# A change to a kernel

A Trainium2 kernel in raw Bass. Each change is traced through the code before it is run; then its result is given, and at the end why.

## The inputs

From the reference program:

~~~python
D_MODEL = 1024
BATCH = 1
SEQ = 256
DEPTH = 2
CHUNK = 64
D_PLE = 256
N_EVEN = (DEPTH + 1) // 2
N_ODD = DEPTH // 2
D_FF = 2816
A_HEADS = 8
A_KV_HEADS = 2
A_GROUP = A_HEADS // A_KV_HEADS
A_HEAD_DIM = 64
A_WIDTH = A_HEADS * A_HEAD_DIM
A_KV_WIDTH = A_KV_HEADS * A_HEAD_DIM
A_WINDOW = 128
A_PREV_CHUNKS = A_WINDOW // CHUNK
B_WIDTH = 512
B_BLOCKS = 8
B_BLOCK = B_WIDTH // B_BLOCKS
B_CONV = 4
RG_C = 8.0
AB_PROJ = A_WIDTH + 2 * A_KV_WIDTH + 2 * B_WIDTH
C_HEADS = 8
C_HEAD_DIM = 128
C_WIDTH = C_HEADS * C_HEAD_DIM
C_CONV = 4
C_PROJ = 4 * C_WIDTH + 2 * C_HEADS
DN_ALPHA = (2.0 * DEPTH) ** 0.25
DN_BETA = (8.0 * DEPTH) ** -0.25
LN_EPS = 1e-5
NORM_EPS = 1e-6
NEG = -1e30
GRID_W = 64
CTX_LEN = 256
HEAD_DIM = 64
A_GROUP_2 = A_HEADS // A_KV_HEADS
B_HEADS = 8
NA_ROWS = 8
NA_COLS = 16
Q_BLOCK = 128
ROPE_THETA = 10000.0
MLA_HEADS = 16
MLA_Q_LORA = 768
MLA_KV_LORA = 256
MLA_NOPE_DIM = 64
MLA_ROPE_DIM = 32
MLA_V_DIM = 64
CONV_WIDTH = 3
N_MOD = 6
EPS = 1e-6
def setup_inputs(seed=0):
    out = dict(first_inputs(seed))
    for name, value in second_inputs(seed + 1).items():
        if name != "x":
            out[name + "_2"] = value
    return out
def setup_inputs(seed=0):
    import zlib
    import numpy as np
    out = dict(_drawn_inputs(seed))
    spreads = {}
    factors = {'ple_bg': 8.0,
     'a_sinks': 8.0,
     'b_conv_b': 5.25,
     'b_ba': 8.0,
     'b_bx': 8.0,
     'c_norm_g': 8.0,
     'ctx_2': 5.83,
     'l0_q_gain_2': 8.0,
     'l0_k_gain_2': 8.0,
     'l0_rpb_2': 27.446,
     'l0_ln1_b_2': 2.795,
     'l0_conv_b_2': 8.0,
     'l0_ln2_b_2': 2.795,
     'l1_cq_gain_2': 8.0,
     'l1_ckv_gain_2': 8.0,
     'l1_w_uq_2': 5.629,
     'l1_ln1_b_2': 2.929,
     'l1_conv_b_2': 36.611,
     'l1_ln2_b_2': 2.867}
    for name, (base, spread) in spreads.items():
        noise = np.random.default_rng([zlib.crc32(name.encode()), seed]).standard_normal(out[name].shape)
        drawn = base * np.exp(spread * noise) if base else spread * noise
        out[name] = jnp.asarray(drawn.astype(out[name].dtype))
    for name, factor in factors.items():
        out[name] = (out[name] * factor).astype(out[name].dtype)
    return out
~~~

## The kernel

This version passes the check below. Parts that the changes do not touch are left out, as marked.

~~~python
from contextlib import ExitStack
import numpy as np
import concourse.bass as bass
from concourse import mybir
F32 = mybir.dt.float32
F32R = mybir.dt.float32r
ACT = mybir.ActivationFunctionType
ALU = mybir.AluOpType
AX = mybir.AxisListType
P = 128
D = 1024
KC = D // P
T = 256
F = 2816
NT = F // P
NPAIR = NT // 2
CH = 64
SLOT = 2048
# ... lines 19 to 22 left out
MLA_H, NOPE, ROPE = 16, 64, 32
# ... lines 24 to 63 left out
RING = 5
# ... lines 65 to 79 left out
FREED = []
FIRST = {}
# ... lines 82 to 85 left out
TILES = []
# ... lines 87 to 91 left out
def _plan():
# ... lines 93 to 164 left out
    first, last, both = TILE0["c_k"], TILE0["c_out"] + 8, TILE0["l0"]
# ... lines 166 to 170 left out
LNS = ["ffn1_0", "ab", "ffn2_0", "ffn1_1", "c", "ffn2_1", "l0_1x", "l0_1c", "l0_2x", "l0_2c", "l1_1", "l1_2"]
Z0 = {"ffn1_0": 0, "ab": 8, "ffn2_0": 16, "ffn1_1": 24, "c": 32, "ffn2_1": 40, "l0_1x": 48, "l0_1c": 56, "l0_2": 64,
      "l1_1": 80, "l1_2": 88}
LN_HALF = {"l0_1c": 1, "l0_2c": 1}
LN_BANKS = {"l0_1c": (0, 1), "l0_2x": (0, 1)}
# ... lines 176 to 186 stand in the diff
    def __init__(self, sem, names):
        self.sem, self.names, self.done = sem, list(names), 0
    def __call__(self, name):
        assert self.names[self.done] == name, (self.names[self.done], name)
        self.done += 1
        return self.sem, 1
    def at(self, name):
        return self.sem, self.names.index(name) + 1
    def end(self):
        return self.sem, len(self.names)
def build_program(nc, wstream, params, consts, xin, cin, pin, wab, out):
    with ExitStack() as top:
        pe, act, dve, pool, sp = nc.tensor, nc.scalar, nc.vector, nc.gpsimd, nc.sync
        sem = lambda name: top.enter_context(nc.semaphore(name))
        place = [-(-nc.sbuf_base // 32) * 32]
        def put(name, shape, dtype=F32, over=None):
            size = 4 * int(np.prod(shape))
            if over is None:
                at = place[0]
                place[0] += -(-size // 32) * 32
                assert place[0] <= nc.sbuf_usable_end, (name, place[0], nc.sbuf_usable_end)
            else:
                base, off = over
                at, room = spots[base]
                assert off + size <= room, (name, off, size, room)
                at += off
            spots[name] = (at, size)
            return nc.alloc_sbuf_tensor_at(name, [P] + list(shape), dtype, offset=at)
        spots = {}
        ring = put("ring", [RING, SLOT])
        XH = put("XH", [8192])
        X, H = put("X", [2, KC, T], over=("XH", 0)), put("H", [2, KC, T], over=("XH", 16384))
        xc = put("xc", [2, KC, 2, T], F32R, ("XH", 0))
        xc_whole = put("xc_whole", [2, KC, 2, T], over=("XH", 0))
        Z = put("Z", [2, KC, T])
        big = put("big", [17408])
# ... lines 223 to 232 left out
        MOD = put("MOD", [2, 48, 2])
        rstd = put("rstd", [2 * T])
        lnv = put("lnv", [2 * T])
        hsc = put("hsc", [3, 4, T])
        hT, sg, cg = (put(n, [4, T], over=("hsc", 4096 * i)) for i, n in enumerate(("hT", "sg", "cg")))
# ... lines 238 to 247 left out
        ps = top.enter_context(nc.psum_tensor("ps", [P, 8, 512], F32))
# ... lines 249 to 254 left out
        row = lambda b: ps[:, b, 0:T]
# ... lines 256 to 258 left out
        slot_loaded = [sem(f"slot_loaded{i}") for i in range(RING)]
        rows_written = [sem(f"rows_written{i}") for i in range(4)]
        high_part, low_part = sem("high_part_done"), sem("low_part_done")
        proj_done, raw_done = sem("proj_tile_done"), sem("raw_tile_done")
        gate_up_done, down_done = sem("gate_up_done"), sem("down_done")
        ada_done, ada_copied = sem("ada_slot_done"), sem("ada_copied")
        x_high, x_low = sem("x_high_done"), sem("x_low_done")
        silu_done, hidden_done = sem("silu_done"), sem("hidden_done")
        hidden_high, hidden_low = sem("hidden_high_done"), sem("hidden_low_done")
        conv_mid, conv_side = sem("conv_mid_done"), sem("conv_side_done")
        z_scaled, z_done, x_done = sem("z_scaled"), sem("z_done"), sem("x_done")
# ... lines 270 to 276 stand in the diff
        scored, maxed, exped, normed = (sem("att_" + n) for n in ("scored", "maxed", "exped", "normed"))
        transposed, p_copied, valued, o_copied = (sem("att_" + n) for n in ("transposed", "p_copied", "valued", "o_copied"))
        sp_v, sp_a = sem("softplus_vector"), sem("softplus_scalar")
        in_order_v, in_order_a = sem("vector_in_order"), sem("scalar_in_order")
        count_v, count_a = [0], [0]
        signal = {"wl": low_part, "pj": proj_done, "gu": gate_up_done, "dn": down_done, "ada": ada_done,
                  "raw": raw_done, "scored": scored}
# ... lines 284 to 291 left out
        def slot(n):
            return ring[:, n % RING, :]
        def loaded(n):
            return slot_loaded[n % RING], 16 * (n // RING + 1)
        def tile_of(i):
            n, down, half = TILES[i]
# ... lines 298 to 300 left out
        def parts_of(i):
            hi, lo = (fwh, fwl) if TILE0["l0"] <= i < TILE0["l1"] else (wh, wl)
            return hi[:, BUF[i], :, :], lo[:, BUF[i], :, :]
        def act_high(i):
            act.wait_ge(*loaded(TILES[i][0]))
# ... lines 306 to 308 left out
            act.activation(parts_of(i)[0], tile_of(i), ACT.Copy).then_inc(high_part, 1)
        def dve_low(i):
            hi, lo = parts_of(i)
# ... lines 312 to 323 left out
        def x_split(name):
            return x_low, 4 * (XSPLITS.index(name) + 1)
# ... lines 326 to 347 left out
        def x_parts(name):
            return 4 * XSPLITS.index(name)
# ... lines 350 to 408 left out
        def ln_half(name):
            return LN_HALF.get(name, 0)
        def ln_banks(name):
            return LN_BANKS.get(name, (4, 5))
        def ln_scratch(name):
            if LNS.index(name) < 6:
                return H[:, 1, 0:4, :], H[:, 0, :, :]
            return ln_sum[:, :, :], ln_sq[:, :, :]
        def ln_cols(name, c):
# ... lines 418 to 428 stand in the diff
            for q in range(4):
                pe.wait_ge(z_paired, 4 * LNS.index(name) + q + 1)
                mm = pe.matmul(row(ln_banks(name)[0]), mean, ln_scratch(name)[0][:, q, :], start=(q == 0), stop=(q == 3))
            mm.then_inc(mean_done, 1)
        def pe_variance(name):
            for q in range(4):
                pe.wait_ge(squares_paired, 4 * LNS.index(name) + q + 1)
                mm = pe.matmul(row(ln_banks(name)[1]), mean, ln_scratch(name)[1][:, 2 * q, :], start=(q == 0),
# ... lines 437 to 454 left out
        def dve_centre(name, q):
            if q == 0:
                dve.wait_ge(mean_done, LNS.index(name) + 1)
            z = z_pair(name, q)
            dve.tensor_tensor(z, z, spread(row(ln_banks(name)[0])), ALU.subtract).then_inc(centred, 1)
        def dve_square_pair(name, q):
            sq = ln_scratch(name)[1]
            dve.wait_ge(squared, 4 * LNS.index(name) + q + 1)
            dve.tensor_tensor(sq[:, 2 * q, :], sq[:, 2 * q, :], sq[:, 2 * q + 1, :], ALU.add).then_inc(squares_paired, 1)
        def dve_scaled(name, q):
            if q == 0:
                dve.wait_ge(rstd_done, LNS.index(name) + 1)
            z = z_pair(name, q)
            dve.tensor_tensor(z, z, spread(rstd[:, 0:T]), ALU.mult).then_inc(z_normed, 1)
        def dve_x_and_low(name, q, affine):
            for c in (2 * q, 2 * q + 1):
                dve.wait_ge(z_normed, 4 * LNS.index(name) + q + 1)
                dve.tensor_scalar(X[:, 0, c, :], Z[:, 0, c, :], pcol(affine[0], c), pcol(affine[1], c), ALU.mult,
                                  ALU.add).then_inc(x_done, 1)
            dve.wait_ge(x_high, x_parts(X_AFTER[name]) + q + 1)
            dve.wait_ge(x_done, 8 * X_MADE.index(name) + 2 * q + 2)
            c = slice(2 * q, 2 * q + 2)
# ... lines 477 to 483 stand in the diff
                                  ALU.add).then_inc(low_whole, 1)
            dve.wait_ge(x_high, x_parts(X_AFTER[name]) + q + 1)
            dve.wait_ge(low_whole, 8 * k + 2 * q + 2)
            c = slice(2 * q, 2 * q + 2)
            dve.tensor_tensor(x_target(name, 1, c), x_whole(name, c), x_target(name, 0, c).bitcast(F32),
                              ALU.subtract).then_inc(x_low, 1)
        def dve_layer_norm(name, affine=None, ahead=()):
            for t in ahead[0:1]:
                dve_low(t)
            for q in range(4):
                dve_centre(name, q)
            for q in range(4):
                dve_square_pair(name, q)
            for t in ahead[1:2]:
                dve_low(t)
            def finish(q):
                if affine is not None:
                    dve_x_and_low(name, q, affine)
                elif name in X_AFTER:
                    dve_modulated_low(name, q)
            dve_scaled(name, 0)
            dve_scaled(name, 1)
            finish(0)
            dve_scaled(name, 2)
            finish(1)
            dve_scaled(name, 3)
            finish(2)
            finish(3)
        def act_square(name, q):
            act.wait_ge(centred, 4 * LNS.index(name) + q + 1)
            act.activation(ln_scratch(name)[1][:, 2 * q:2 * q + 2, :], z_pair(name, q), ACT.Square).then_inc(squared, 1)
        def act_factor(name):
            i, eps = LNS.index(name), int(LNS.index(name) >= 6)
            act.wait_ge(var_done, i + 1)
            act.activation(lnv[:, 0:T], row(ln_banks(name)[1]), ACT.Ln, bias=ln_eps[:, eps:eps + 1]).then_inc(ln_done, 1)
            act.wait_ge(ln_done, i + 1)
            act.activation(rstd[:, 0:T], lnv[:, 0:T], ACT.Exp, scale=-0.5).then_inc(rstd_done, 1)
        def act_x_high(name, c, affine=None):
            g, b = ln_cols(name, c) if affine is None else (pcol(affine[0], c), pcol(affine[1], c))
            act.wait_ge(z_normed, 4 * LNS.index(name) + c // 2 + 1)
            h = act.activation(x_target(name, 0, c), Z[:, ln_half(name), c, :], ACT.Identity, scale=g, bias=b)
            if c % 2:
                h.then_inc(x_high, 1)
        def act_layer_norm(name, affine=None, ada_mms=0, ahead=(), beside=None):
# ... lines 528 to 537 left out
            for c in range(KC):
                act_x_high(name, c, affine)
            act_ada(ada_mms)
        def x_normed(name):
            return x_done, 8 * (X_MADE.index(name) + 1)
        def act_scale(name, halves=slice(0, 1)):
            if name in X_AFTER.values():
                act.wait_ge(x_high, x_parts(name) + 4)
# ... lines 546 to 556 stand in the diff
            if c1 == KC:
                z.then_inc(z_scaled, 1)
        def dve_ln_columns():
            for n, (g, b, layer, part) in enumerate((("l0_ln1g", "l0_ln1b", 0, 3), ("l0_ln2g", "l0_ln2b", 1, 0),
                                                     ("l1_ln1g", "l1_ln1b", 1, 3))):
                shift = MOD[:, layer, 8 * part:8 * part + 8, :]
                scale = MOD[:, layer, 8 * part + 8:8 * part + 16, :]
# ... lines 564 to 569 left out
            done.then_inc(ln_cols_made, 1)
        def pe_ffn(f, name):
# ... lines 572 to 584 left out
            def gate_up_first():
                pe.wait_ge(low_part, i0 + 2)
                for c in range(KC):
                    if c % 2 == 0:
                        pe.wait_ge(x_low, x_parts(name) + c // 2 + 1)
# ... lines 590 to 610 left out
        def act_ffn(f, name, src, conv=None, ahead=0, copies=0):
# ... lines 612 to 616 left out
            def hidden(t):
# ... lines 618 to 621 left out
                else:
                    v = NT * (f - 4) + t
                    act.activation(cg[:, k, :], gate, ACT.Identity, scale=pcol(f"l{conv}_cw", NT + t),
                                   bias=pcol(f"l{conv}_cb", t)).then_inc(conv_mid, 1)
# ... lines 626 to 687 left out
        def pe_raw_tiles(section, first, n_tiles, kc, rhs, N, bank, per_slot=2, M=P):
            for t in range(n_tiles):
                n = AT[section, first + t // per_slot]
                if t % per_slot == 0:
                    pe.wait_ge(*loaded(n))
                w = slot(n)[:, 0:kc * per_slot * M].rearrange("p (c m) -> p c m", c=kc)
                at, b = (t % per_slot) * M, bank(t)
                for c in range(kc):
                    mm = pe.matmul(ps[0:M, b, 0:N], w[:, c, at:at + M], rhs(c), start=(c == 0), stop=(c == kc - 1))
                mm.then_inc(raw_done, 1)
        def pe_tokens(w, kc, lhs, n_tt, cols, bank):
            for tt in range(n_tt):
                b = bank(tt)
                for c in range(kc):
                    mm = pe.matmul(ps[:, b, 0:cols], lhs(c, tt), w[:, c, :], start=(c == 0), stop=(c == kc - 1))
                mm.then_inc(raw_done, 1)
# ... lines 704 to 787 left out
        def act_attention(A, beside=()):
            n, G, base = A["n"], A["G"], ATT0[A["name"]]
            K = 1024 // G
            for i in range(n + 3):
# ... lines 792 to 799 left out
                if i < n:
# ... lines 801 to 806 left out
                    for m in range(G):
                        e = act.activation(A["pb"][i % 3][:, m * K:(m + 1) * K],
                                           ps[:, banks[m // per], (m % per) * K:(m % per + 1) * K], ACT.Exp,
                                           bias=nm[:, m:m + 1], accum_out=den[:, m:m + 1])
# ... lines 811 to 862 left out
            pe_two_tiles(t0, 0, 1, x_parts("ab"))
# ... lines 864 to 1037 left out
        def dve_add_branch(section, name, t, coef, half=0):
# ... lines 1039 to 1111 left out
        E, M, Tm, L64 = L, P0, PT1, LT
        S = [None, put("c_S1", [8, P], over=("big", 40960)), put("c_S2", [8, P], over=("big", 45056)),
             put("c_S3", [8, P], over=("hsc", 0))]
# ... lines 1115 to 1139 left out
        both = lambda *names: [(n, g) for n in names for g in G2]
# ... lines 1141 to 1162 left out
            def tile(t):
                if t >= 26:
                    pe.wait_ge(c_z_a, t - 25)
                elif t >= 2:
                    pe.wait_ge(c_conv, t - 1)
                pe_tile(t0 + t, t % 2)
# ... lines 1169 to 1845 left out
        ring_low = put("ring_low", [RING, SLOT], F32R, ("ring", 0))
# ... lines 1847 to 1850 left out
        E_BANK = [0, 1, 2, 3, 6]
# ... lines 1852 to 1879 left out
        def pe_slot_tile(s, half, b, hi, lo, ready=None, before=0, N=2 * T):
            w_hi, w_lo = slot_parts(s)
# ... lines 1882 to 1894 left out
        E_Q = [(lambda t=t: e_qA[:, t, :]) for t in range(4)] + [lambda: e_kA[:, :]]
# ... lines 1896 to 1935 left out
        def pe_even_mixer():
            hi, lo = (lambda c: e_xh[:, :, c, :]), (lambda c: e_xl[:, :, c, :])
# ... lines 1938 to 1979 left out
            w_hi = e_wh[:, :, :].rearrange("p j (c m) -> p j c m", c=KC)
            w_lo = ring_low[:, n % RING:n % RING + 2, :].rearrange("p j (c m) -> p j c m", c=KC)
# ... lines 1982 to 2065 left out
        def dve_even_mixer():
# ... lines 2067 to 2082 left out
            for u in range(5):
# ... lines 2084 to 2088 left out
                dst, tile, rn = E_Q[u](), ps[:, E_BANK[u], :], e_rn[:, u % 2, :]
                if u < 4:
                    vdone(dve.scalar_tensor_tensor(dst, tile, pcol("q_gain"), rn, ALU.mult, ALU.mult))
                    dve.tensor_scalar(dst, dst, 0.125, None, ALU.mult).then_inc(e_norm_v, 1)
                else:
                    dve.scalar_tensor_tensor(dst, tile, pcol("k_gain"), rn, ALU.mult, ALU.mult).then_inc(e_norm_v, 1)
# ... lines 2095 to 2111 left out
            def y_low(j, q):
                c = slice(2 * q, 2 * q + 2)
                dve.wait_ge(e_y_high, 4 * j + q + 1)
                dve.tensor_tensor(e_yl[:, j, c, :], e_y[:, j, c, :], e_yh[:, j, c, :].bitcast(F32),
                                  ALU.subtract).then_inc(e_y_low, 1)
            dve_attention(att_f, [idle] * 3 + [lambda: dve_slot_low(9), lambda: dve_slot_low(10), idle]
                          + [lambda q=q: y_low(0, q) for q in range(4)])
            dve_slot_low(11)
# ... lines 2120 to 2125 stand in the diff
            ((6, "free", 0), (8, "big", 16384), (8, "big", 49152)))]
        f_high, f_low, f_bank, f_down20 = sem("f_high"), sem("f_low"), sem("f_bank_done"), sem("f_down20_done")
        def hidden_of(t):
            return (f_hidden[0], t) if t < 6 else (f_hidden[1], t - 6) if t < 14 else (f_hidden[2], t - 14)
        F0, G0 = TILE0["l0"], NT * FFNS.index("l0")
        B0 = F0 + 5 * NPAIR
# ... lines 2132 to 2198 left out
        def act_both_ffn():
# ... lines 2200 to 2218 left out
            def hidden(t, ahead=()):
                k, n = t % 2, G0 + t
                act.wait_ge(gate_up_done, n + 1)
                act.activation(fcg[:, k, :, :], ps[:, 4 + 2 * k, :].rearrange("p (j n) -> p j n", j=2), ACT.Identity,
                               scale=pcol("l0_cw", NT + t), bias=pcol("l0_cb", t)).then_inc(conv_mid, 1)
# ... lines 2224 to 2230 left out
            def last_high(m):
# ... lines 2232 to 2238 left out
                act.activation(fh[:, m % 2, :, :], buf[:, at:at + 2, j, :], ACT.Copy).then_inc(f_high, 1)
# ... lines 2240 to 2259 left out
            for m in range(1, 2 * NPAIR):
                last_high(m)
                if m + 2 < 2 * NPAIR:
                    act_high(B0 + m + 2)
                k = m - NPAIR
                if k in (1, 2):
                    act_square("l0_2x", 2 * k - 2)
                    act_square("l0_2x", 2 * k - 1)
# ... lines 2268 to 2281 stand in the diff
            dve.scalar_tensor_tensor(z, y, MOD[:, 0, 40 + o, j:j + 1], z, ALU.mult, ALU.add).then_inc(z_done, 1)
        def dve_both_ffn():
            def branch(j, t):
                name = ("l0_1x", "l0_1c")[j]
# ... lines 2286 to 2288 left out
            dve.wait_ge(ln_cols_made, 1)
# ... lines 2290 to 2356 left out
            dve.wait_ge(z_scaled, ZIN["l0_c"])
            dve.wait_ge(*tile_done(B0 - 1))
            for m in range(1, 2 * NPAIR):
# ... lines 2360 to 2368 left out
                if k == 0:
# ... lines 2370 to 2373 left out
                    dve.wait_ge(*tile_done(B0 + NPAIR - 1))
                    dve_last_branch(0, 6)
                    dve_last_branch(0, 7)
                    dve_pair("l0_2x", 3, z + 12)
                if k in (1, 2):
                    dve_centre("l0_2x", 2 * k - 2)
                    dve_centre("l0_2x", 2 * k - 1)
                if k in (3, 4):
                    dve_square_pair("l0_2x", 2 * k - 6)
# ... lines 2383 to 2388 stand in the diff
            dve_last_branch(1, 4)
            dve_last_branch(1, 5)
            dve_pair("l0_2c", 2, z + 14)
            dve.wait_ge(*tile_done(B0 + 2 * NPAIR - 1))
# ... lines 2393 to 2410 stand in the diff
        m_scale = float((NOPE + ROPE) ** -0.5)
        def m_scores(i, banks):
            qt, hp = i // 8, i % 8
# ... lines 2414 to 2416 left out
                               stop=True)
            return mm
        att_m = dict(name="m", n=16, G=2, scores=m_scores, sink=None, pb=hsc_pb, pt=H_pt,
# ... lines 2420 to 2431 stand in the diff
                if t == 3:
                    pe_variance("l0_2c")
# ... lines 2434 to 2485 stand in the diff
            pe.wait_ge(o_copied, ATT0["m"] + 16)
            def bank_out(t):
                if t >= 4:
                    pe.wait_ge(z_done, Z0["l1_1"] + t - 3)
                return t % 4
            pe_raw_tiles("l1_out", 0, 8, KC, lambda c: m_y[:, c, :], T, bank_out)
        def act_odd_mixer():
            R_IN = RAW0["l1_in"]
            def rsqrt(i, N):
                act.wait_ge(*m_v_.at(f"eps{i}"))
                act.activation(m_rq[:, i, 0:N], m_rq[:, i, 0:N], ACT.Ln).then_inc(*m_a(f"ln{i}"))
                act.wait_ge(*m_a.at(f"ln{i}"))
# ... lines 2498 to 2525 stand in the diff
            for s_ in range(2):
                for tt in range(4):
                    act.wait_ge(*raw_tile("l1_ukv", 8 + 4 * s_ + tt))
                    act.activation(m_v[:, tt, s_ * 512:(s_ + 1) * 512], ps[:, tt, :],
# ... lines 2530 to 2542 stand in the diff
                dve.wait_ge(*m_a.at(f"rs{i}"))
                for c in range(n):
# ... lines 2545 to 2550 stand in the diff
            dve.tensor_tensor(kr, kr, const("cosM")[0:ROPE, :], ALU.mult).then_inc(*m_v_("krot"))
            dve.wait_ge(*m_v_.at("krot"))
            dve.tensor_tensor(kr, kr, m_tmp[0:ROPE, :], ALU.add).then_inc(*m_v_("k_rope"))
            dve.wait_ge(*m_v_.at("k_rope"))
            dve.tensor_copy(m_k[NOPE:NOPE + ROPE, :, :],
                            m_kr[0:ROPE, :].unsqueeze(1).broadcast_to([ROPE, MLA_H, 2 * T])).then_inc(*m_v_("k_spread"))
            for t in range(8):
# ... lines 2558 to 2563 stand in the diff
                vdone(dve.tensor_tensor(m_qr[:, t, :], m_qr[:, t, :], const("cosM"), ALU.mult))
                dve.tensor_tensor(m_qr[:, t, :], m_qr[:, t, :], m_tmp[:, :], ALU.add).then_inc(*m_v_(f"qrope{t}"))
# ... lines 2566 to 2571 stand in the diff
                dve.tensor_copy(m_k[0:NOPE, 2 * t + 1, :], ps[64:128, t % 4, :]).then_inc(*m_v_(f"kn{t}"))
            dve_attention(att_m)
            for t in range(8):
                dve_add_branch("l1_out", "l1_1", t, MOD[:, 1, 16 + t, 0:1])
                if t % 2:
                    dve_pair("l1_1", t // 2)
# ... lines 2578 to 2600 left out
        def act_program():
# ... lines 2602 to 2611 left out
            act_layer_norm("ffn1_0", ("ln_g00", "ln_b00"), 64, ahead=tiles("ab_in"))
            act_mixer_ab()
            act_layer_norm("ab", ("ln_g01", "ln_b01"), 128, ahead=tiles("ffn2_0"))
            act_ffn(1, "ffn2_0", None, ahead=2)
            act_layer_norm("ffn2_0", ("ln_g02", "ln_b02"), ahead=tiles("ple_g_0"),
                           beside=lambda: act_ple_proj(0, 0))
# ... lines 2618 to 2620 left out
            act_layer_norm("ffn1_1", ("ln_g10", "ln_b10"), 192, ahead=tiles("c_k"))
# ... lines 2622 to 2624 left out
            act_layer_norm("ffn2_1", ("ln_g12", "ln_b12"), ahead=tiles("ple_g_1"),
                           beside=lambda: act_ple_proj(1, 0))
# ... lines 2627 to 2634 left out
            act_layer_norm("l1_1", ahead=tiles("l1"))
# ... lines 2636 to 2640 left out
            for c in range(0, KC, 2):
                act.wait_ge(z_normed, 4 * LNS.index("l1_2") + c // 2 + 1)
                act.activation(X[:, 0, c, :], Z[:, 0, c, :], ACT.Identity, scale=pcol("l1_ln2g", c),
                               bias=pcol("l1_ln2b", c)).then_inc(x_done, 1)
        def dve_program():
# ... lines 2646 to 2649 left out
            half = lambda c: 0.5
            dve_ffn(0, "ffn1_0", X[:, 0], half)
            dve_layer_norm("ffn1_0", ("ln_g00", "ln_b00"), tiles("ab_in"))
            dve_mixer_ab()
            dve_layer_norm("ab", ("ln_g01", "ln_b01"), tiles("ffn2_0"))
            dve_ffn(1, "ffn2_0", None, half, ahead=2)
            dve_layer_norm("ffn2_0", ("ln_g02", "ln_b02"), tiles("ple_g_0"))
            dve_ple(0)
            dve_ffn(2, "ffn1_1", X[:, 0], half)
            dve_layer_norm("ffn1_1", ("ln_g10", "ln_b10"), tiles("c_k"))
# ... lines 2660 to 2662 left out
            dve_layer_norm("ffn2_1", ("ln_g12", "ln_b12"), tiles("ple_g_1"))
# ... lines 2664 to 2668 left out
            dve_layer_norm("l1_1", None, tiles("l1"))
# ... lines 2670 to 2694 left out
def _slots(dst, w, width):
    f = _features(w)
    for j in range(0, w.shape[1], width):
        part = f[:, :, j:j + width].reshape(P, -1)
        dst[j // width, :, 0:part.shape[1]] = part
def _ffn_slots(dst, wg, wu, wd):
    for p in range(NPAIR):
        cols = slice(p * 2 * P, (p + 1) * 2 * P)
# ... lines 2703 to 2705 left out
def _both_ffn_slots(dst, wg, wu, wd):
    for p in range(NPAIR):
        cols = slice(p * 2 * P, (p + 1) * 2 * P)
# ... lines 2709 to 2722 left out
def _neighbourhood(rpb):
# ... lines 2724 to 2726 left out
    rows, cols = k // 64 - q // 64 + 7, np.where(inside, k % 64 - q % 64 + 15, 31)
# ... lines 2728 to 2730 left out
def _rope_tables(dim, copies):
    pos = np.arange(T)
    rows, cols = (pos // 64).astype(np.float32), (pos % 64).astype(np.float32)
# ... lines 2734 to 2740 left out
    def put(name, a):
        n = dict(CONSTS)[name]
        c[:, CCOL[name]:CCOL[name] + n] = a[:, 0:n]
# ... lines 2744 to 2785 left out
    for name, at in (("c_q", 0), ("c_k", D), ("c_v", 2 * D), ("c_z", 3 * D)):
# ... lines 2787 to 2801 left out
    def put(name, a):
        a = np.asarray(a).reshape(-1, P).T
        pv[:, PCOL[name]:PCOL[name] + a.shape[1]] = a
# ... lines 2805 to 2825 left out
    both = np.stack([x["c_2"][0], x["c_ctx_2"]], axis=-1)
# ... lines 2827 to 2832 left out
    for which, name in enumerate(("b_wa", "b_wx")):
# ... lines 2834 to 2849 left out
~~~

## The check

Each version is built for the chip and then run in the instruction-level simulator with its race detector on. The run must end, and the outputs must be finite and agree with the reference within bounds. A version can fail by a data race, a semaphore race, a deadlock, NaN or inf, wrong values, a read of memory that it has not written, or a refusal by the build. The simulator fills memory that was never written with NaN and refuses most reads of bytes that still belong to an earlier tile.

## Change 1, to the kernel above

~~~diff
--- before.py
+++ after.py
@@ -176,11 +176,11 @@
 LN_COLS = ["l0_1", "l0_2", "l1_1"]
 X_MADE = ["ffn1_0", "ab", "ffn2_0", "ffn1_1", "c", "ffn2_1", "l1_2"]
 X_AFTER = {"ffn1_0": "ab", "ab": "ffn2_0", "ffn2_0": "ple0", "ffn1_1": "c", "c": "ffn2_1", "ffn2_1": "ple1",
-           "l0_1x": "l0_x", "l0_1c": "l0_c", "l1_1": "l1"}
+           "l0_1x": "l0_x", "l0_1c": "l0_c", "l0_2x": "l1_x", "l0_2c": "l1_c", "l1_1": "l1"}
 FFN_LN = {"ffn1_0": "ffn1_0", "ffn2_0": "ffn2_0", "ffn1_1": "ffn1_1", "ffn2_1": "ffn2_1", "l1": "l1_2"}
 ZIN = {k: i + 1 for i, k in enumerate(["ffn1_0", "ab", "ffn2_0", "ffn1_1", "c", "ffn2_1", "even", "l0_x", "l0_c",
                                        "odd", "l1"])}
-XSPLITS = ["ffn1_0", "ab", "ab2", "ffn2_0", "ple0", "ffn1_1", "c", "c2", "ffn2_1", "ple1", "l0_x", "l0_c", "l1"]
+XSPLITS = ["ffn1_0", "ab", "ab2", "ffn2_0", "ple0", "ffn1_1", "c", "c2", "ffn2_1", "ple1", "l0_x", "l0_c", "l1_x", "l1_c", "l1"]
 ATT = [("ab", 8), ("e", 32), ("f", 16), ("m", 32)]
 ATT0 = {"ab": 0, "e": 4, "f": 20, "m": 28}
 class Steps:
@@ -270,7 +270,7 @@
         mean_done, centred, squared, var_done = (sem(n) for n in ("mean_done", "centred", "squared", "var_done"))
         ln_done, rstd_done, z_normed, eps_set = (sem(n) for n in ("ln_done", "rstd_done", "z_normed", "eps_set"))
         z_paired, squares_paired, down_bank = sem("z_paired"), sem("squares_paired"), sem("down_bank_done")
-        ln_cols_made, h_made, low_whole = sem("ln_columns_made"), sem("h_made"), sem("low_whole")
+        ln_cols_made, low_whole = sem("ln_columns_made"), sem("low_whole")
         ple_proj, ple_gate, x_ple, ple_bias = (sem(n) for n in ("ple_proj", "ple_gate", "x_ple", "ple_bias"))
         mod_ready, mod_rows = sem("mod_ready"), sem("mod_transposed")
         cond_ready = sem("cond_ready")
@@ -418,11 +418,11 @@
             n, j = LN_COLS.index(name[0:4]), ln_half(name)
             return (ln_col[:, n, k, c, j:j + 1] for k in range(2))
         def x_target(name, part, c):
-            if name in ("l0_1x", "l0_1c"):
+            if name[0:2] == "l0":
                 return xc[:, ln_half(name), c, part, :]
             return xs[:, c, part, :]
         def x_whole(name, c):
-            if name in ("l0_1x", "l0_1c"):
+            if name[0:2] == "l0":
                 return xc_whole[:, ln_half(name), c, 1, :]
             return xs_whole[:, c, 1, :]
         def pe_mean(name):
@@ -477,7 +477,7 @@
             dve.tensor_tensor(xs[:, c, 1, :], X[:, 0, c, :], xs[:, c, 0, :].bitcast(F32), ALU.subtract).then_inc(x_low, 1)
         def dve_modulated_low(name, q):
             k = x_parts(X_AFTER[name]) // 4 - XSPLITS.index("l0_x")
-            for c in (2 * q, 2 * q + 1):
+            for c in (2 * q, 2 * q + 1) if name != "l0_2x" else ():
                 g, b = ln_cols(name, c)
                 dve.wait_ge(z_normed, 4 * LNS.index(name) + q + 1)
                 dve.tensor_scalar(x_whole(name, c), Z[:, ln_half(name), c, :], g, b, ALU.mult,
@@ -546,11 +546,8 @@
             act.activation(Z[:, halves, :, :], X[:, halves, :, :], ACT.Copy, scale=ALPHA).then_inc(z_scaled, 1)
         def act_residual(name, c0=0, c1=KC):
             n, j = LN_COLS.index(name[0:4]), ln_half(name)
-            if name in X_AFTER:
-                act.wait_ge(*x_split(X_AFTER[name]))
-                act.wait_ge(x_high, x_parts(X_AFTER[name]) + 4)
-            else:
-                act.wait_ge(h_made, KC)
+            act.wait_ge(*x_split(X_AFTER[name]))
+            act.wait_ge(x_high, x_parts(X_AFTER[name]) + 4)
             for c in range(c0, c1):
                 z = act.activation(Z[:, j, c, :], Z[:, j, c, :], ACT.Identity, scale=ln_res[:, n, 0, c:c + 1],
                                    bias=ln_res[:, n, 1, c:c + 1])
@@ -2120,6 +2117,34 @@
             dve_slot_low(12)
             for q in range(4):
                 y_low(1, q)
+        M_SLOTS = ([("l1_in", j, 2 * KC * P) for j in range(4)] + [("l1_in", 4, KC * ROPE)]
+                   + [("l1_uq", j, 12 * P) for j in range(6)] + [("l1_ukv", j, 2 * KC * P) for j in range(2)])
+        m_wh = [put("m_wh", [2, SLOT], F32R, ("big", 16384)), put("m_wh1", [1, SLOT], F32R, ("Z", 8192)),
+                put("m_wh2", [2, SLOT], F32R, ("XH", 0))]
+        m_w_high, m_w_low = sem("m_w_high"), sem("m_w_low")
+        def m_load(s):
+            return FIRST[M_SLOTS[s][0]] + M_SLOTS[s][1]
+        def m_high(s):
+            k, j = (0, s % 2) if s < 5 else (1, 0) if s == 5 else (2, s % 2)
+            return m_wh[k][:, j, 0:M_SLOTS[s][2]]
+        def m_low(s):
+            return ring_low[:, m_load(s) % RING, 0:M_SLOTS[s][2]]
+        def m_parts(s, kc, width):
+            return (w[:, 0:kc * width].rearrange("p (c m) -> p c m", c=kc) for w in (m_high(s), m_low(s)))
+        def act_m_high(s):
+            act.wait_ge(*loaded(m_load(s)))
+            if s < 2:
+                act.wait_ge(f_low, NPAIR + 7)
+            elif s == 5:
+                act.wait_ge(*x_split("l1_c"))
+                act.wait_ge(x_high, x_parts("l1_c") + 4)
+            else:
+                act.wait_ge(raw_done, FREED[m_load(4 if s == 6 else s - 2)][1])
+            act.activation(m_high(s), slot(m_load(s))[:, 0:M_SLOTS[s][2]], ACT.Copy).then_inc(m_w_high, 1)
+        def dve_m_low(s):
+            dve.wait_ge(m_w_high, s + 1)
+            dve.tensor_tensor(m_low(s), slot(m_load(s))[:, 0:M_SLOTS[s][2]], m_high(s).bitcast(F32), ALU.subtract
+                              ).then_inc(m_w_low, 1)
         fh, fl = put("fh", [2, 2, T], F32R, ("big", 65536)), put("fl", [2, 2, T], F32R, ("PT_", 0))
         fsg, fcg = put("fsg", [2, 2, T], over=("hsc", 0)), put("fcg", [2, 2, T], over=("hsc", 4096))
         f_hidden = [put(f"f_hidden{k}", [n, 2, T], over=(b, at)) for k, (n, b, at) in enumerate(
@@ -2268,14 +2293,15 @@
                 if k == 5:
                     act_factor("l0_2x")
                 if 6 <= k < 10:
-                    act_modulated("l0_2x", 2 * (k - 6))
-                    act_modulated("l0_2x", 2 * (k - 6) + 1)
+                    for c in (2 * (k - 6), 2 * (k - 6) + 1):
+                        act_x_high("l0_2x", c)
+                        act_whole("l0_2x", c)
+                if k in (7, 9):
+                    act_m_high(k // 8)
             act_residual("l0_2x")
-        def act_modulated(name, c):
+        def act_whole(name, c):
             g, b = ln_cols(name, c)
-            act.wait_ge(z_normed, 4 * LNS.index(name) + c // 2 + 1)
-            act.activation(H[:, ln_half(name), c, :], Z[:, ln_half(name), c, :], ACT.Identity, scale=g,
-                           bias=b).then_inc(h_made, 1)
+            act.activation(x_whole(name, c), Z[:, ln_half(name), c, :], ACT.Identity, scale=g, bias=b).then_inc(low_whole, 1)
         def dve_last_branch(j, o):
             y = ps[:, o, j * T:(j + 1) * T] if o < 4 else ps[:, 4 + 2 * j + (o - 4) // 2, (o % 2) * T:(o % 2 + 1) * T]
             z = Z[:, j, o, :]
@@ -2383,6 +2409,10 @@
                     dve_square_pair("l0_2x", 2 * k - 5)
                 if 6 <= k < 10:
                     dve_scaled("l0_2x", k - 6)
+                if k >= 7:
+                    dve_modulated_low("l0_2x", k - 7)
+                if k == 9:
+                    dve_m_low(0)
             dve_pair("l0_2c", 0, z + 6)
             dve_pair("l0_2c", 1, z + 8)
             dve.wait_ge(f_bank, 2)
@@ -2393,18 +2423,23 @@
             dve_last_branch(1, 6)
             dve_last_branch(1, 7)
             dve_pair("l0_2c", 3, z + 16)
+            dve_m_low(1)
         m_q, m_k = put("m_q", [MLA_H, T], over=("big", 0)), put("m_k", [MLA_H, 2 * T], over=("big", 16384))
         m_v = put("m_v", [4, MLA_H * 64], over=("big", 49152))
         m_y = put("m_y", [8, T], over=("X", 8192))
-        m_cq, m_cq_sq = m_y[:, 0:6, :], X[:, 0, 0:6, :]
+        m_cqw, m_cql = put("m_cqw", [6, T], over=("big", 49152)), put("m_cql", [6, T], F32R, ("big", 49152))
+        m_cqs, m_cqh = put("m_cqs", [6, T], over=("big", 55296)), put("m_cqh", [6, T], F32R, ("big", 55296))
+        m_ckvw, m_ckvl = put("m_ckvw", [2, 2 * T], over=("hsc", 4096)), put("m_ckvl", [2, 2 * T], F32R, ("hsc", 4096))
+        m_ckvs, m_ckvh = put("m_ckvs", [2, 2 * T], over=("hsc", 0)), put("m_ckvh", [2, 2 * T], F32R, ("hsc", 0))
         two = lambda buf: buf[:, :, :].rearrange("p (a b) n -> p a (b n)", a=2)
-        m_ckv, m_ckv_sq, m_rq = two(sg), two(hT), two(cg)
+        m_rq = two(cg)
         m_kr, m_qr, m_tmp = (put(n, s, over=("free", o)) for n, s, o in
                              (("m_kr", [2 * T], 0), ("m_qr", [4, T], 2048), ("m_tmp", [T], 6144)))
-        m_a = Steps(sem("m_scalar"), [f"cq{t}" for t in range(6)] + ["ln0", "rs0", "ckv0", "ckv1", "kr", "ln1", "rs1"]
-                    + [f"qn{t}" for t in range(8)] + [f"qr{t}" for t in range(4)] + [f"kn{t}" for t in range(8)]
+        m_a = Steps(sem("m_scalar"), [f"cq{t}" for t in range(6)] + ["ln0", "rs0", "cqh0", "cqh1", "cqh2", "ckv0", "ckv1", "kr",
+                                                                          "ln1", "rs1", "qn0", "qn1", "ckvh0", "ckvh1"]
+                    + [f"qn{t}" for t in range(2, 8)] + [f"qr{t}" for t in range(4)] + [f"kn{t}" for t in range(8)]
                     + [f"v{s}{t}" for s in range(2) for t in range(4)])
-        m_v_ = Steps(sem("m_vector"), ["eps0", "cq", "eps1", "ckv", "krot", "k_rope", "k_spread"]
+        m_v_ = Steps(sem("m_vector"), ["eps0", "cq", "cql", "eps1", "ckv", "ckvl", "krot", "k_rope", "k_spread"]
                      + [f"qn{t}" for t in range(8)] + [f"qrope{t}" for t in range(4)] + ["q_rope"]
                      + [f"kn{t}" for t in range(8)])
         m_p = Steps(sem("m_tensor"), ["sum0", "sum1", "rot"] + [f"qrot{t}" for t in range(4)])
@@ -2420,12 +2455,20 @@
                      v=lambda i, hh, g, k: m_v[:, k, 64 * (2 * (i % 8) + g):64 * (2 * (i % 8) + g) + 64],
                      o=lambda i: m_y[:, i % 8:i % 8 + 1, (i // 8) * P:(i // 8 + 1) * P])
         def pe_odd_mixer():
-            pe.wait_ge(h_made, KC)
-            half, both = lambda c: H[:, 0, c, :], lambda c: H[:, :, c, :]
             def total(sq, n, N, b, name):
                 for c in range(n):
                     mm = pe.matmul(ps[:, b, 0:N], ones, sq[:, c, :], start=(c == 0), stop=(c == n - 1))
                 mm.then_inc(*m_p(name))
+            def tile(s, at, M, b, kc, hi, lo, N, width):
+                w_hi, w_lo = m_parts(s, kc, width)
+                pe.wait_ge(m_w_low, s + 1)
+                for c in range(kc):
+                    pe.matmul(ps[0:M, b, 0:N], w_hi[:, c, at:at + M], hi(c), start=(c == 0), stop=False)
+                    pe.matmul(ps[0:M, b, 0:N], w_lo[:, c, at:at + M], hi(c), start=False, stop=False)
+                    mm = pe.matmul(ps[0:M, b, 0:N], w_hi[:, c, at:at + M], lo(c), start=False, stop=(c == kc - 1))
+                mm.then_inc(raw_done, 1)
+            half = lambda part: lambda c: xc[:, 0, c, part, :]
+            both = lambda part: lambda c: xc[:, :, c, part, :]
             def bank_cq(t):
                 if t == 1:
                     pe_mean("l0_2c")
@@ -2434,52 +2477,62 @@
                 if t >= 4:
                     pe.wait_ge(*m_a.at(f"cq{t - 4}"))
                 return t % 4
-            pe_raw_tiles("l1_in", 0, 6, KC, half, T, bank_cq)
+            pe.wait_ge(*x_split("l1_x"))
+            for t in range(6):
+                tile(t // 2, (t % 2) * P, P, bank_cq(t), KC, half(0), half(1), T, 2 * P)
             pe.wait_ge(*m_a.at("cq5"))
-            total(m_cq_sq, 6, T, 4, "sum0")
-            pe.wait_ge(h_made, 2 * KC)
-            pe_raw_tiles("l1_in", 3, 2, KC, both, 2 * T, lambda t: 2 + t)
-            pe_raw_tiles("l1_in", 4, 1, KC, both, 2 * T, lambda t: 0, per_slot=1, M=ROPE)
+            total(m_cqs, 6, T, 4, "sum0")
+            pe.wait_ge(*x_split("l1_c"))
+            for t in range(2):
+                tile(3, t * P, P, 2 + t, KC, both(0), both(1), 2 * T, 2 * P)
+            tile(4, 0, ROPE, 0, KC, both(0), both(1), 2 * T, ROPE)
             pe.wait_ge(*m_a.at("ckv1"))
-            total(m_ckv_sq, 2, 2 * T, 5, "sum1")
+            total(m_ckvs, 2, 2 * T, 5, "sum1")
             pe.wait_ge(*m_a.at("kr"))
             pe.matmul(ps[0:ROPE, 6, 0:T], const("rot")[0:ROPE, 0:ROPE], m_kr[0:ROPE, 0:T], start=True,
                       stop=True).then_inc(*m_p("rot"))
-            pe.wait_ge(*m_v_.at("cq"))
+            pe.wait_ge(*m_v_.at("cql"))
             def bank_qn(t):
                 if t >= 4:
                     pe.wait_ge(*m_a.at(f"qn{t - 4}"))
                     pe.wait_ge(*m_v_.at(f"qn{t - 4}"))
                 return t % 4
-            pe_raw_tiles("l1_uq", 0, 8, 6, lambda c: m_cq[:, c, :], T, bank_qn)
+            cq = lambda part: lambda c: part[:, c, :]
+            for t in range(8):
+                tile(5 + t // 2, (t % 2) * P, P, bank_qn(t), 6, cq(m_cqh), cq(m_cql), T, 2 * P)
             def bank_qr(t):
                 pe.wait_ge(*m_a.at(f"qn{4 + t}"))
                 pe.wait_ge(*m_v_.at(f"qn{4 + t}"))
                 return t % 4
-            pe_raw_tiles("l1_uq", 4, 4, 6, lambda c: m_cq[:, c, :], T, bank_qr)
+            for t in range(4):
+                tile(9 + t // 2, (t % 2) * P, P, bank_qr(t), 6, cq(m_cqh), cq(m_cql), T, 2 * P)
             for t in range(4):
                 pe.wait_ge(*m_a.at(f"qr{t}"))
                 pe.matmul(ps[:, 4 + t, 0:T], const("rot"), m_qr[:, t, :], start=True, stop=True).then_inc(*m_p(f"qrot{t}"))
-            pe.wait_ge(*m_v_.at("ckv"))
+            pe.wait_ge(*m_v_.at("ckvl"))
             def bank_kn(t):
                 if t >= 4:
                     pe.wait_ge(*m_a.at(f"kn{t - 4}"))
                     pe.wait_ge(*m_v_.at(f"kn{t - 4}"))
                 return t % 4
-            pe_raw_tiles("l1_ukv", 0, 8, 2, lambda c: m_ckv[:, c, :], 2 * T, bank_kn, per_slot=8)
-            n = FIRST["l1_ukv"] + 1
-            w = slot(n).rearrange("p (c m) -> p c m", c=2)
-            pe.wait_ge(*loaded(n))
+            for t in range(8):
+                tile(11, t * P, P, bank_kn(t), 2, cq(m_ckvh), cq(m_ckvl), 2 * T, D)
+            w_hi, w_lo = m_parts(12, 2, D)
+            pe.wait_ge(m_w_low, 13)
             for s_ in range(2):
-                def bank_v(tt):
+                cols = slice(512 * s_, 512 * s_ + 512)
+                for tt in range(4):
                     if s_ == 0:
                         pe.wait_ge(*m_a.at(f"kn{4 + tt}"))
                         pe.wait_ge(*m_v_.at(f"kn{4 + tt}"))
                     else:
                         pe.wait_ge(*m_a.at(f"v0{tt}"))
-                    return tt
-                pe_tokens(w[:, :, s_ * 512:(s_ + 1) * 512], 2, lambda c, tt: m_ckv[:, c, tt * P:(tt + 1) * P], 4, 512,
-                          bank_v)
+                    at = slice(tt * P, (tt + 1) * P)
+                    for c in range(2):
+                        pe.matmul(ps[:, tt, :], m_ckvh[:, c, at], w_hi[:, c, cols], start=(c == 0), stop=False)
+                        pe.matmul(ps[:, tt, :], m_ckvh[:, c, at], w_lo[:, c, cols], start=False, stop=False)
+                        mm = pe.matmul(ps[:, tt, :], m_ckvl[:, c, at], w_hi[:, c, cols], start=False, stop=(c == 1))
+                    mm.then_inc(raw_done, 1)
             pe.wait_ge(*m_a.end())
             pe.wait_ge(*m_v_.end())
             pe_attention(att_m)
@@ -2498,28 +2551,50 @@
                 act.activation(m_rq[:, i, 0:N], m_rq[:, i, 0:N], ACT.Exp, scale=-0.5).then_inc(*m_a(f"rs{i}"))
             for t in range(6):
                 act.wait_ge(raw_done, R_IN + t + 1)
-                act.activation(m_cq_sq[:, t, :], row(t % 4), ACT.Square)
-                act.activation(m_cq[:, t, :], row(t % 4), ACT.Copy).then_inc(*m_a(f"cq{t}"))
+                act.activation(m_cqs[:, t, :], row(t % 4), ACT.Square)
+                act.activation(m_cqw[:, t, :], row(t % 4), ACT.Copy).then_inc(*m_a(f"cq{t}"))
                 if t == 0:
                     for q in range(4):
                         act_square("l0_2c", q)
+                if t == 1:
+                    act_m_high(2)
                 if t == 2:
                     act_factor("l0_2c")
+                    for c in range(4):
+                        act_x_high("l0_2c", c)
+                if t == 3:
+                    act_m_high(3)
+                    for c in range(4, KC):
+                        act_x_high("l0_2c", c)
+            act_m_high(4)
             rsqrt(0, T)
+            act_m_high(5)
+            act.wait_ge(*m_v_.at("cq"))
+            for q in range(3):
+                act.activation(m_cqh[:, 2 * q:2 * q + 2, :], m_cqw[:, 2 * q:2 * q + 2, :], ACT.Copy).then_inc(*m_a(f"cqh{q}"))
             for t in range(2):
                 act.wait_ge(raw_done, R_IN + 7 + t)
-                act.activation(m_ckv_sq[:, t, :], ps[:, 2 + t, :], ACT.Square)
-                act.activation(m_ckv[:, t, :], ps[:, 2 + t, :], ACT.Copy).then_inc(*m_a(f"ckv{t}"))
+                act.activation(m_ckvs[:, t, :], ps[:, 2 + t, :], ACT.Square)
+                act.activation(m_ckvw[:, t, :], ps[:, 2 + t, :], ACT.Copy).then_inc(*m_a(f"ckv{t}"))
             act.wait_ge(raw_done, R_IN + 9)
             act.activation(m_kr[0:ROPE, :], ps[0:ROPE, 0, :], ACT.Copy).then_inc(*m_a("kr"))
+            act_m_high(6)
             rsqrt(1, 2 * T)
             for t in range(8):
                 act.wait_ge(*raw_tile("l1_uq", t))
                 act.activation(m_q[0:NOPE, 2 * t, :], ps[0:64, t % 4, 0:T], ACT.Copy,
                                scale=m_scale).then_inc(*m_a(f"qn{t}"))
+                if t == 1:
+                    act.wait_ge(*m_v_.at("ckv"))
+                    for c in range(2):
+                        act.activation(m_ckvh[:, c, :], m_ckvw[:, c, :], ACT.Copy).then_inc(*m_a(f"ckvh{c}"))
+                if t % 2:
+                    act_m_high(7 + t // 2)
             for t in range(4):
                 act.wait_ge(*raw_tile("l1_uq", 8 + t))
                 act.activation(m_qr[:, t, :], row(t % 4), ACT.Copy, scale=m_scale).then_inc(*m_a(f"qr{t}"))
+                if t % 2:
+                    act_m_high(11 + t // 2)
             for t in range(8):
                 act.wait_ge(*raw_tile("l1_ukv", t))
                 act.activation(m_k[0:NOPE, 2 * t, :], ps[0:64, t % 4, :], ACT.Copy).then_inc(*m_a(f"kn{t}"))
@@ -2530,13 +2605,23 @@
                                    ACT.Copy).then_inc(*m_a(f"v{s_}{tt}"))
             act_attention(att_m)
         def dve_odd_mixer():
-            dve_layer_norm("l0_2c")
-            for c in range(KC):
-                g, b = ln_cols("l0_2c", c)
-                dve.wait_ge(z_normed, 4 * LNS.index("l0_2c") + c // 2 + 1)
-                dve.tensor_scalar(H[:, 1, c, :], Z[:, 1, c, :], g, b, ALU.mult, ALU.add).then_inc(h_made, 1)
-            for i, (name, dst, N, n, gain) in enumerate((("cq", m_cq, T, 6, "cq_gain"),
-                                                         ("ckv", m_ckv, 2 * T, 2, "ckv_gain"))):
+            for q in range(4):
+                dve_centre("l0_2c", q)
+            for q in range(4):
+                dve_square_pair("l0_2c", q)
+            dve_m_low(2)
+            dve_scaled("l0_2c", 0)
+            dve_scaled("l0_2c", 1)
+            dve_modulated_low("l0_2c", 0)
+            dve_scaled("l0_2c", 2)
+            dve_modulated_low("l0_2c", 1)
+            dve_m_low(3)
+            dve_scaled("l0_2c", 3)
+            dve_modulated_low("l0_2c", 2)
+            dve_modulated_low("l0_2c", 3)
+            dve_m_low(4)
+            for i, (name, dst, N, n, gain) in enumerate((("cq", m_cqw, T, 6, "cq_gain"),
+                                                         ("ckv", m_ckvw, 2 * T, 2, "ckv_gain"))):
                 dve.wait_ge(*m_p.at(f"sum{i}"))
                 dve.tensor_scalar(m_rq[:, i, 0:N], ps[:, 4 + i, 0:N], 1.0 / (n * P), 1e-6, ALU.mult,
                                   ALU.add).then_inc(*m_v_(f"eps{i}"))
@@ -2545,6 +2630,17 @@
                     s = dve.scalar_tensor_tensor(dst[:, c, :], dst[:, c, :], pcol(gain, c), m_rq[:, i, 0:N], ALU.mult,
                                                  ALU.mult)
                 s.then_inc(*m_v_(name))
+                dve.wait_ge(*m_v_.at(name))
+                if name == "cq":
+                    dve_m_low(5)
+                    dve.wait_ge(*m_a.at("cqh2"))
+                    dve.tensor_tensor(m_cql[:, :, :], m_cqw[:, :, :], m_cqh[:, :, :].bitcast(F32), ALU.subtract
+                                      ).then_inc(*m_v_("cql"))
+                    dve_m_low(6)
+                else:
+                    dve.wait_ge(*m_a.at("ckvh1"))
+                    dve.tensor_tensor(m_ckvl[:, :, :], m_ckvw[:, :, :], m_ckvh[:, :, :].bitcast(F32), ALU.subtract
+                                      ).then_inc(*m_v_("ckvl"))
             dve.wait_ge(*m_p.at("rot"))
             kr = m_kr[0:ROPE, 0:T]
             vdone(dve.tensor_tensor(m_tmp[0:ROPE, :], ps[0:ROPE, 6, 0:T], const("sinM")[0:ROPE, :], ALU.mult))
@@ -2558,6 +2654,9 @@
                 dve.wait_ge(*raw_tile("l1_uq", t))
                 dve.tensor_scalar(m_q[0:NOPE, 2 * t + 1, :], ps[64:128, t % 4, 0:T], m_scale, None,
                                   ALU.mult).then_inc(*m_v_(f"qn{t}"))
+                if t % 2:
+                    dve_m_low(7 + t // 2)
+            dve_m_low(11)
             for t in range(4):
                 dve.wait_ge(*m_p.at(f"qrot{t}"))
                 vdone(dve.tensor_tensor(m_tmp[:, :], ps[:, 4 + t, 0:T], const("sinM"), ALU.mult))
@@ -2566,6 +2665,8 @@
                 dve.wait_ge(*m_v_.at(f"qrope{t}"))
                 for j in range(4):
                     s = dve.tensor_copy(m_q[NOPE:NOPE + ROPE, 4 * t + j, :], m_qr[32 * j:32 * j + 32, t, :])
+                if t == 1:
+                    dve_m_low(12)
             s.then_inc(*m_v_("q_rope"))
             for t in range(8):
                 dve.wait_ge(*raw_tile("l1_ukv", t))
~~~

### Trace

1. Hunks in order.
- Tables: `X_AFTER` gains `l0_2x`→`l1_x` and `l0_2c`→`l1_c`; `XSPLITS` gains both before `l1`.
- Semaphores: `h_made` goes.
- `x_target` and `x_whole`: every `l0` name goes to `xc`.
- `dve_modulated_low`: skips its own whole write for `l0_2x`.
- `act_residual`: always waits on `x_low` and `x_high`.
- New `M_SLOTS`, `m_wh*` (over big 16384, Z 8192, XH 0), `m_w_high`, `m_w_low`.
- Both-FFN loops: `act_x_high`, `act_whole`, `act_m_high`, `dve_modulated_low`, `dve_m_low`.
- New `m_cq*` (big 49152 and 55296) and `m_ckv*` (hsc 0 and 4096); step names.
- `pe_odd_mixer`, `act_odd_mixer`, `dve_odd_mixer`: three-product F32R tiles.

2. Do the split counters still agree? `x_parts("l1_x")` = 48, `l1_c` = 52, `l1` = 56. `act_x_high` signals on odd c, 4 per name, and `dve_modulated_low` gives four `x_low` per name. `l1` is moved by 8 parts and receives 8 more. For `low_whole`, k is 2 for `l1_x`, 3 for `l1_c`, 4 for `l1`. `l0_2x` gets its 8 from ScalarE in `act_whole`, `l0_2c` its 8 from VectorE, so 16→24→32. The counts close.

3. Can the two engines incrementing `low_whole` meet a wait wrongly? VectorE waited for 16 before the later norms could run, and ScalarE's eight follow `z_normed` of `l0_2x`. VectorE's last `l0_2x` part waits for 16+6+2 = 24 before `l0_2c` adds any. Part q in between waits for 18+2q, all from one engine in order. No mixture is possible.

4. FFN tail, NPAIR = 11. ScalarE writes c = 0,1 at k=6, through c = 6,7 at k=9. VectorE runs `dve_modulated_low("l0_2x", k - 7)` for k = 7..10, q = 0..3. ScalarE's norm writes at k=6 need only `dve_scaled` at k=6. `act_whole` has no wait of its own, but `act_x_high(c)` just before it waited on `z_normed` for the same pair. `xc[:,0]` is XH 0..16384; the printed gate/up work that reads the earlier `xc` precedes this last pass on TensorE. `act_residual("l0_2x")` comes after the loop and waits for part 52 of `x_low`, met at k=10. VectorE at k=9 waits only for ScalarE's k=7 work. No cycle.

5. Does `m_wh` at big 16384..32768 hit live hidden data? `f_hidden[1]` is 8·2·256·4 = 16384 bytes there, t = 6..13. Pair 6 of the second half-pass holds t = 12,13, which is m = 17. `act.wait_ge(f_low, NPAIR + 7)` waits for 18, parts m = 0..17 if one increment per part starts at m = 0; those increments are left out. ScalarE reaches it at m = 18, having issued `last_high(17)`, so it can also be met.

6. Slot contents. `M_SLOTS` indices: 0..4 `l1_in`, 5..10 `l1_uq`, 11..12 `l1_ukv`. Widths 2048, 256, 1536, 2048 equal the old kc·per_slot·M. `k // 8` gives 0 at k=7 and 1 at k=9. `m_load` assumes consecutive slots in a section; the `_plan` lines are left out. TensorE still increments `raw_done` in the old counts: 6+2+1, 8+4, 8+8.

7. Buffer reuse in `m_wh`. s=2 replaces s=0 at t=1, after raw R_IN+2; s=3 at t=3 after R_IN+4; s=4 after t=5. s=5 uses Z half 1, guarded by `x_split("l1_c")` and the matching `x_high`: all readers of normalized Z half 1 are done. s=6 writes XH 0..8192, the `xc` half read by all `l1_in` tiles; it waits for `FREED[m_load(4)]`, the ninth raw tile. s=7 onward waits for s−2: s=7 for 5, s=8 for 6, s=12 for 10. s=7 has no predecessor in j=1 and finds `xc` dead. VectorE's read of the high part precedes TensorE's use through `m_w_low`, so the raw count also covers it.

8. `m_y` at XH 8192 overlaps j=1, used last by s=11. Attention on TensorE starts after the kn and v matmuls, and the output copies follow its scores. The Trainium skill states MATMULs complete in program order. `m_k` (big 16384..49152) overlaps `m_wh`; its first writer is `k_spread`, behind `m_p` "rot", which TensorE issues after tile 4. Closed.

9. `l0_2c` norm against tiles, looking for a cycle. TensorE tile 0 needs `m_w_low` 1; tile 1 first does `pe_mean`; tile 2 needs 2, supplied by `dve_m_low(1)`. VectorE centres, ScalarE squares at t=0, VectorE pairs, then `dve_m_low(2)` needs ScalarE at t=1, thus tile 1. `pe_variance` at tile 3 needs only pairs. ScalarE's factor at t=2 needs it; `act_x_high` 0..3 needs `dve_scaled` 0 and 1, both before `dve_m_low(3)`. That low needs ScalarE t=3 and raw R_IN+4, slot 1. c = 4..7 need `dve_scaled` 2 and 3; 3 follows low(3), whose high is issued before those x_high. Then low(4). Acyclic.

10. Latent path. VectorE makes cq, then low(5): ScalarE issues high(5) before its wait on "cq". Then `cqh2`, `cql`, and low(6), whose high comes after "kr". "kr" needs tiles 3 and 4, with lows 4 and 5 already done. "eps1" follows. VectorE waits for `ckvh1`, after ScalarE's qn1, which needs tiles 0 and 1 of uq: `cql` and `m_w_low` 6, both earlier. Tile 2 needs low(6), done. Does ScalarE's t=1 wait for "ckv" depend on qn? No, only on "rs1". Acyclic.

11. Later slots. ScalarE high(7),(8),(9),(10) at t=1,3,5,7; VectorE lows at the same t. Tile t=4 needs low(7), available after VectorE's qn1. qr tiles 0,1 need low(9), tiles 2,3 low(10). `dve_m_low(11)` waits for ScalarE after qr1, needing only tile 9's slot. `dve_m_low(12)` at qrope t=1 needs qr3, which TensorE finishes before qrot. The `Steps` assertions hold: ScalarE order cq, ln0, rs0, cqh, ckv, kr, ln1, rs1, qn0, qn1, ckvh, qn2..; VectorE eps0, cq, cql, eps1, ckv, ckvl.

12. In-place parts. `m_cqh` overwrites the squares after "cq", hence after sum0. `m_cql` overwrites `m_cqw` after `cqh2`, after ScalarE read it. VectorE reads its own gained rows only after `dve.wait_ge(*m_v_.at(name))`; the Trainium skill calls same-engine waits often required. `ckv` is the same with `ckvh1`. Bytes: cqw 49152..55296, cqs 55296..61440, inside `f_hidden[2]`; TensorE's raw tile 0 is issued after the last FFN matmuls, which consume the final fh and fl. `m_v` overwrites them only after all uq matmuls. ckv buffers are 4096 bytes each, and `m_rq` is at 8192.

13. Banks: cq tiles 0..3 with cq waits; ckv 2,3 after cq5; kr bank 0 after cq5; uq after "kr" and `ckv1`; sums in 4 and 5, after centre and factor reads. No matmul exceeds 512 fp32 columns, and group starts are the first matmul of their bank. F32R operands are written as F32R by ScalarE Copy/Identity or VectorE subtract; high and low have equal dtypes in every product.

14. Ring: `m_low` overwrites its loaded slot after the high copy and itself read it; the reload follows the raw count of the last TensorE reader. hi·hi + lo·hi + hi·lo keeps accuracy. All new buffers are overlays within their hosts (Z 8192+8192 = 16384).

15. The riskiest access is the weight split written over `f_hidden[1]`, closed by the `f_low` wait of step 5; next the XH reuse, closed by `FREED[m_load(4)]`. No fault was found in printed lines; the remainder rests on left-out counts. A pass is forecast.

Verdict before the run: it passes the check (chance of passing: 82 in 100).

### Result

The version passed the check. It also gave the right result on a Trainium2 chip.

## Why change 1 passed

A near version failed with a data race:

~~~text
RaceCondition: Single-core race (core 0)
WRITE(m_wh2_154) without proper synchronization with prior op READ(xc_53) which is PE instruction #12975, but this WRITE is only synchronized with PE instructions through #12962.
Prior Instruction I-14331 :  PE Matmult out=[dt.float32@ps_set+1024:[[4096, 128], [1, 512]]] in=[dt.float32r@xc_53_set+2048:[[8192, 128], [4096, 2], [1, 256]], dt.float32r@m_wh_153_set+3072:[[4096, 128], [1, 128]]] start_tensor_calc=False stop_tensor_calc=False tile_size=(128, 128) tile_position=(0, 0) 
[cut]
~~~

From that version to this one:

~~~diff
--- before.py
+++ after.py
@@ -2120,10 +2120,12 @@
         M_SLOTS = ([("l1_in", j, 2 * KC * P) for j in range(4)] + [("l1_in", 4, KC * ROPE)]
                    + [("l1_uq", j, 12 * P) for j in range(6)] + [("l1_ukv", j, 2 * KC * P) for j in range(2)])
-        m_wh = [put("m_wh", [2, SLOT], F32R, ("big", 16384)), put("m_wh2", [2, SLOT], F32R, ("XH", 0))]
+        m_wh = [put("m_wh", [2, SLOT], F32R, ("big", 16384)), put("m_wh1", [1, SLOT], F32R, ("Z", 8192)),
+                put("m_wh2", [2, SLOT], F32R, ("XH", 0))]
         m_w_high, m_w_low = sem("m_w_high"), sem("m_w_low")
         def m_load(s):
             return FIRST[M_SLOTS[s][0]] + M_SLOTS[s][1]
         def m_high(s):
-            return m_wh[0][:, s % 2, 0:M_SLOTS[s][2]] if s < 5 else m_wh[1][:, s % 2, 0:M_SLOTS[s][2]]
+            k, j = (0, s % 2) if s < 5 else (1, 0) if s == 5 else (2, s % 2)
+            return m_wh[k][:, j, 0:M_SLOTS[s][2]]
         def m_low(s):
             return ring_low[:, m_load(s) % RING, 0:M_SLOTS[s][2]]
@@ -2134,6 +2136,9 @@
             if s < 2:
                 act.wait_ge(f_low, NPAIR + 7)
+            elif s == 5:
+                act.wait_ge(*x_split("l1_c"))
+                act.wait_ge(x_high, x_parts("l1_c") + 4)
             else:
-                act.wait_ge(raw_done, FREED[m_load(2 if s in (5, 6) else s - 2)][1])
+                act.wait_ge(raw_done, FREED[m_load(4 if s == 6 else s - 2)][1])
             act.activation(m_high(s), slot(m_load(s))[:, 0:M_SLOTS[s][2]], ACT.Copy).then_inc(m_w_high, 1)
         def dve_m_low(s):
@@ -2568,5 +2573,4 @@
             for q in range(3):
                 act.activation(m_cqh[:, 2 * q:2 * q + 2, :], m_cqw[:, 2 * q:2 * q + 2, :], ACT.Copy).then_inc(*m_a(f"cqh{q}"))
-            act_m_high(6)
             for t in range(2):
                 act.wait_ge(raw_done, R_IN + 7 + t)
@@ -2575,4 +2579,5 @@
             act.wait_ge(raw_done, R_IN + 9)
             act.activation(m_kr[0:ROPE, :], ps[0:ROPE, 0, :], ACT.Copy).then_inc(*m_a("kr"))
+            act_m_high(6)
             rsqrt(1, 2 * T)
             for t in range(8):
~~~

The place most easily broken is the reuse of `xc` for weight parts. Slots 3 and 4, the `both` tiles, still read `xc` after slot 2 is finished.

The near version put s=5 in `m_wh2[1]`, which starts at XH byte 8192, and, besides its load, waited only on `FREED[m_load(2 if s in (5, 6) else s - 2)]`. Its message names a WRITE of `m_wh2` against PE #12975. That matmul reads `xc` at element 2048 (byte 8192, c=4, part 0) with `m_wh` at 3072 (j=1, c=4), so it is the first ckv tile of slot 3. Synchronization ended at #12962. The 13 between fits 12 matmuls for c=0..3 plus the first for c=4, so the synchronization likely ended at `sum0`, which ScalarE had covered through "eps0" in `rsqrt(0, T)`; the `FREED` wait itself ends earlier, at slot 2's last tile. The write is therefore s=5, whose 6144 bytes run from 8192 to 14336.

This version moves s=5 to `m_wh1`, over Z half 1, behind `x_split("l1_c")` and the matching `x_high`. Then s=6 takes XH 0 behind `FREED[m_load(4 if s == 6 else s - 2)]`, and s=7 takes j=1 after slot 5.

The rule, from message and code: a buffer last read by another engine may be overwritten only after a wait covering that last reader, here slot 4's tile, not slot 2's. The simulator and the chip run both passed.

The trace in hindsight. Step 7 decided it: it closes both the Z and XH reuse.

False in step 4: "VectorE at k=9 waits only for ScalarE's k=7 work". At k=9, q=2 waits for c=4,5, which ScalarE writes at k=8; still no cycle. Step 4 also calls the gate/up work that reads the earlier `xc` "printed", but the TensorE lines of the both-stream FFN are left out, so that order was assumed.

False in step 7: "s=6 writes XH 0..8192". It writes 1536 columns, 6144 bytes.

False in step 11: "needing only tile 9's slot". `act_m_high(11)` also waits on `loaded(m_load(11))`.

Step 5 guessed the `f_low` count, and steps 6, 7 and 14 rested on unprinted `_plan` and `FREED` contents; the pass settles these for the simulator. Step 15 ranked `f_hidden[1]` riskiest, while the near run failed at XH.

To carry over. When a change lays new weight buffers over an activation buffer, check that each writer's wait covers the last tile reading those bytes, not merely the previous slot of the weight ring.
